# A change to a kernel

A Trainium2 kernel in raw Bass. Each change is traced through the code before it is run; then its result is given, and at the end why.

## The inputs

From the reference program:

~~~python
D_MODEL = 2048
BATCH = 1
SEQ = 256
DEPTH = 1
HEAD_DIM = 128
N_HEADS = D_MODEL // HEAD_DIM
N_FOX_HEADS = N_HEADS // 2
N_NSA_HEADS = N_HEADS - N_FOX_HEADS
NSA_GROUP = 4
NSA_KV_HEADS = N_NSA_HEADS // NSA_GROUP
D_MIX = (N_FOX_HEADS + N_NSA_HEADS) * HEAD_DIM
CMP_BLOCK = 32
CMP_STRIDE = 16
SLC_BLOCK = 64
SLC_TOPK = 16
WINDOW = 512
Q_BLOCK = 128
D_FF = -(-8 * D_MODEL // (3 * 256)) * 256
RMS_EPS = 1e-6
NEG_INF = -1e30
FORCE_SCORE = 1e9
FOX_W = N_FOX_HEADS * HEAD_DIM
NSA_W = N_NSA_HEADS * HEAD_DIM
KV_W = NSA_KV_HEADS * HEAD_DIM
IN_SPLITS = (FOX_W, FOX_W, FOX_W, N_FOX_HEADS, NSA_W, KV_W, KV_W, KV_W, KV_W, KV_W, KV_W, 3 * N_NSA_HEADS)
IN_WIDTH = sum(IN_SPLITS)
N_ATTN_HEADS = 8
ATTN_WIDTH = N_ATTN_HEADS * HEAD_DIM
N_CONV_GROUPS = 8
CONV_CH = N_CONV_GROUPS * HEAD_DIM
MIX_WIDTH = ATTN_WIDTH + CONV_CH
IN_COLS = 3 * ATTN_WIDTH + 2 * CONV_CH
CONV_K = 31
MOBA_BLOCK = 256
MOBA_TOPK = 3
Q_CHUNK = 128
N_MOD = 6
LN_EPS = 1e-5
NEG_INF_2 = -1e30
def setup_inputs(seed=0):
    out = dict(first_inputs(seed))
    for name, value in second_inputs(seed + 1).items():
        if name != "x":
            out[name + "_2"] = value
    return out
def setup_inputs(seed=0):
    import zlib
    import numpy as np
    out = dict(_drawn_inputs(seed))
    spreads = {}
    factors = {'attn_norm': 4.545,
     'fox_q_norm': 8.0,
     'fox_k_norm': 8.0,
     'nsa_q_norm': 8.0,
     'cmp_k_norm': 8.0,
     'slc_k_norm': 8.0,
     'win_k_norm': 8.0,
     'cmp_pos_k': 28.553,
     'cmp_pos_v': 7.786,
     'ffn_norm': 3.858,
     'mix_pre_g_2': 8.0,
     'mix_post_g_2': 181.127,
     'conv_b_2': 57.04,
     'conv_ln_g_2': 171.843,
     'conv_ln_b_2': 179.377,
     'ffn_pre_g_2': 182.105,
     'ffn_post_g_2': 200.0}
    for name, (base, spread) in spreads.items():
        noise = np.random.default_rng([zlib.crc32(name.encode()), seed]).standard_normal(out[name].shape)
        drawn = base * np.exp(spread * noise) if base else spread * noise
        out[name] = __import__('jax').numpy.asarray(drawn.astype(out[name].dtype))
    for name, factor in factors.items():
        out[name] = (out[name] * factor).astype(out[name].dtype)
    return out
~~~

## The kernel

This version passes the check below. Parts that the changes do not touch are left out, as marked.

~~~python
def build_two_blocks(nc, io, out):
# ... lines 2 to 7 stand in the diff
    AX = mybir.AxisListType
    P = 128
    T, D = io["x"].shape[1], io["x"].shape[2]
    TT = T // P
    KD = D // P
    FF = io["w_gate"].shape[2]
    HD = io["fox_q_norm"].shape[1]
# ... lines 15 to 19 left out
    KPU = 2
    NU = KD // KPU
# ... lines 22 to 25 left out
    CONV_K, CONV_CH = io["conv_w_2"].shape[1], io["conv_w_2"].shape[2]
# ... lines 27 to 59 left out
    S_IN1 = []
    prev = None
    for n0, cons in IN1:
        S_IN1.append(chunk("w_in", n0, "act", prev))
# ... lines 64 to 95 left out
    def ffn(tag, dst, ada_list, f, prev=None):
# ... lines 97 to 101 left out
        for g, n in enumerate(groups):
# ... lines 103 to 145 left out
            for p in range(2):
                a = [None, None]
                if al:
                    k_, c_, d_ = al.pop(0)
                    a = ada_pair(k_, c_, d_)
                for h in range(2):
                    m = 2 * p + h
                    steps.append(chunk("w_down" + tag, m * CW, "mid", prev, k0=4 * done, nu=kc // KPU, ada=a[h],
# ... lines 154 to 171 left out
    S_IN2 = []
# ... lines 173 to 183 left out
    for i, (n0, cons) in enumerate(IN2):
# ... lines 185 to 199 left out
        S_IN2.append(chunk("w_in_2", n0, "act", prev, conv=cv, products=prods))
# ... lines 201 to 204 left out
    S_FFN2, LAST_FFN2 = ffn("_2", "y", [None] + [("row2", 5 * D + q * CW, q * CW) for q in range(4)], 1)
    ROW_AT = {}
    for s_ in S_OUT1 + S_OUT2 + S_FFN2:
        for trip in range(s_.get("loop", 1)):
            for c_ in s_.get("body", [s_]):
                a_ = c_["ada"]
                if a_ and a_["half"] == 1:
                    ROW_AT[a_["row"] + trip] = a_["A"] + 8 * trip + 4
    assert sorted(ROW_AT) == list(range(n_row[0]))
    C_IN1 = len(S_IN1)
    LAST_C = {"in1": C_IN1, "out1": S_OUT1[-1]["C"] + 1, "ffn1": S_FFN1[-1]["C"] + 1,
              "in2": S_IN2[-1]["C"] + 1, "out2": S_OUT2[-1]["C"] + 1, "ffn2": S_FFN2[-1]["C"] + 1}
    LAST_U = {"ffn1": S_FFN1[-1]["U"] + S_FFN1[-1]["nu"], "ffn2": S_FFN2[-1]["U"] + S_FFN2[-1]["nu"], "in1": U_CMP, "out2": S_OUT2[-1]["U"] + NU, "in2": S_IN2[-1]["U"] + NU}
# ... lines 218 to 224 stand in the diff
    SQUARES += [(4, t, q) for t in range(TT) for q in range(2)]
    SQUARES += [(5, t, q) for q in range(D // CW) for t in range(TT)]
    SQ_AT = {key: n + 1 for n, key in enumerate(SQUARES)}
    TURNS = [c for _, c in IN1 if c[0] != "value"] + [c for _, c in IN2 if c[0] not in ("value", "keep_a")]
    NORMED = [c for _, c in IN1 if c[0] in ("normed", "kv")]
    consumer_of = {}
    def note(steps, last):
        for s in steps:
            for trip in range(s.get("loop", 1)):
                for c in s.get("body", [s]):
# ... lines 235 to 239 left out
    note(S_IN1, LAST1)
    note(S_OUT1, LAST_OUT1)
    note(S_FFN1, LAST_FFN1)
    note(S_IN2, LAST2)
    note(S_OUT2, LAST_OUT2)
    note(S_FFN2, LAST_FFN2)
    READ, n_free = {}, [0, 0]
    for C in range(len(consumer_of)):
# ... lines 248 to 266 left out
    with top:
# ... lines 268 to 276 left out
        x_res = sb("x_res", [P, TT, D])
# ... lines 278 to 296 left out
        raw = sb("raw", [P, RAW_SLOTS, KPU, CW])
        w_hi = sb("w_hi", [P, SPLIT_SLOTS, KPU, CW], F32R)
        w_lo = sb("w_lo", [P, SPLIT_SLOTS, KPU, CW], F32R)
        ysb = sb("ysb", [P, TT, CW])
        zsb = sb("zsb", [P, TT, CW])
# ... lines 302 to 308 left out
        norm_scale = sb("norm_scale", [P, 4, KD])
        norm_shift = sb("norm_shift", [P, 4, KD])
# ... lines 311 to 323 left out
        act_hi = sb("act_hi", [P, KD, T], F32R, right, "right")
# ... lines 325 to 405 left out
        bank = [top.enter_context(nc.psum_tensor(f"bank{i}", [P, CW], F32)) for i in range(8)]
        def acc(C):
            return [bank[2 * (C % 2)], bank[2 * (C % 2) + 1]]
        TURN = [bank[4], bank[5]]
        MISC = [bank[6], bank[7]]
# ... lines 411 to 423 left out
        xn_ready_a, xn_ready_d, xn_turned, full_ready = (sem("xn_ready_a"), sem("xn_ready_d"), sem("xn_turned"),
                                                         sem("full_ready"))
        y_gated, small_folded = sem("y_gated"), sem("small_folded")
        act_hi_done, act_lo_done = sem("act_hi_done"), sem("act_lo_done")
# ... lines 428 to 460 left out
        diag_made, rs_spread = sem("diag_made"), sem("rs_spread")
# ... lines 462 to 464 left out
        def wait_read(eng, C, r=None):
# ... lines 466 to 515 left out
        def _(sp):
            sp.dma_start(rows0[0:KD, :], ROWS0[0][0]).then_inc(gain_loaded, 16)
            for i, (n0, n1) in enumerate(zip(X_CUTS, X_CUTS[1:])):
# ... lines 519 to 521 left out
                if i < RAW_SLOTS:
                    sp.dma_start(raw[:, i], W["w_in"][:, KPU * i:KPU * i + KPU, 0:CW]).then_inc(raw_loaded[i], 16)
# ... lines 524 to 539 left out
            def ada_load(c, r, i):
# ... lines 541 to 548 left out
                sp.dma_start(ada_raw[:, unit % 2], W["ada_w_2"][:, k:k + KPU, bass.ds(n0, CW)]).then_inc(
# ... lines 550 to 554 left out
            def load(c, r):
                for u in range(c["nu"]):
# ... lines 557 to 562 left out
                    sp.dma_start(raw[:, R % RAW_SLOTS], W[c["w"]][:, k:k + KPU, bass.ds(n0, CW)]).then_inc(
# ... lines 564 to 580 left out
            for u in range(RAW_SLOTS):
                slot_free(c0["R"] + u, None, 0)
                sp.dma_start(raw[:, (c0["R"] + u) % RAW_SLOTS],
                             W["w_out"][:, KPU * u:KPU * u + KPU, 0:CW]).then_inc(
                    raw_loaded[(c0["R"] + u) % RAW_SLOTS], 16)
            def load_out1(c, r):
                if c is c0:
                    sp.wait_ge(scored, FOX_H)
                    for u in range(c["nu"]):
                        R = c["R"] + u
                        if u >= RAW_SLOTS:
                            slot_free(R, r, 0)
                            sp.dma_start(raw[:, R % RAW_SLOTS],
                                         W["w_out"][:, KPU * u:KPU * u + KPU, 0:CW]).then_inc(
# ... lines 595 to 609 left out
            for h in range(2):
                sp.wait_ge(x_out, h + 1)
                sp.dma_start(out[0, 0:P, h * D // 2:(h + 1) * D // 2],
                             x_res[:, 0, h * D // 2:(h + 1) * D // 2]).then_inc(out_stored, 16)
            for n, (c0, c1) in enumerate(((0, 1024), (1024, 1536), (1536, D))):
                sp.wait_ge(x_out, 3 + n)
                sp.dma_start(out[0, P:T, c0:c1], x_res[:, 1, c0:c1]).then_inc(out_stored, 16)
            sp.wait_ge(out_stored, 16 * 5)
        @block.gpsimd
        def _(pool):
            n = [0]
            def link(ins):
                n[0] += 1
                ins.then_inc(chain_p, 1)
                pool.wait_ge(chain_p, n[0])
# ... lines 625 to 630 left out
            pool.memset(norm_shift[:, 0:2, :], 0.0).then_inc(tables_made, 1)
# ... lines 632 to 693 left out
            for half in range(2):
                pool.wait_ge(turn_out_a, TURNS.index(("glu", half)) + 1)
                pool.wait_ge(turn_out_d, TURNS.index(("glu", half)) + 1)
                for g in [g for g in CONV_POOL if g // 4 == half]:
                    pool.tensor_scalar(convT[:, g, :], uT[:, g, 0:T], conv_w_cols[:, g, 0:1], cols[:, 86 + g:87 + g],
                                       ALU.mult, ALU.add).then_inc(conv_pool, 1)
# ... lines 700 to 715 left out
        def _(pe):
            pe.wait_ge(ident_made, 1)
            pe.wait_ge(gain_loaded, 16)
            pe.transpose(MISC[0][:, 0:KD], rows0[0:KD, :], ident[0:KD, 0:KD]).then_inc(gain_turned, 1)
            def turn_params():
                pe.wait_ge(gain_ready, 1)
                pe.wait_ge(params_loaded, 16 * N_PARAM)
                pe.transpose(MISC[0][:, 0:110], rows0[0:110, :], ident[0:110, 0:110])
                pe.transpose(MISC[0][:, 128:192], rows1[:, :], ident[0:64, 0:64])
                for g in range(CONV_G):
                    ins = pe.transpose(MISC[1][:, 32 * g:32 * g + CONV_K], conv_rows[:, g * P:(g + 1) * P],
                                       ident[0:CONV_K, 0:CONV_K])
                ins.then_inc(cols_turned, 1)
            def turn_x(i):
# ... lines 730 to 734 left out
                if i >= 2:
                    pe.wait_ge(act_hi_done, i - 1)
                    pe.wait_ge(act_lo_done, i - 1)
                for c in range(KPU):
                    k = KPU * j + c
                    for t in range(TT):
                        ins = pe.transpose(TURN[i % 2][:, (c * TT + t) * P:(c * TT + t + 1) * P],
                                           x_res[:, t, k * P:(k + 1) * P], ident[:, :])
                ins.then_inc(xn_turned, 1)
            def early_gemm(c):
                turn_x(0)
                turn_x(1)
# ... lines 747 to 753 stand in the diff
                elif c is S_IN1[3]:
                    gemm(c, r, after=small_gemm)
                elif c is S_IN1[SMALL_OUT + 2]:
                    gemm(c, r, after=lambda u: cum_gemm() if u == 6 else None)
                elif c is S_IN1[-1]:
                    gemm(c, r, after=lambda u: first_scores(0) if u == NU - 2 else None)
                else:
                    gemm(c, r)
            def out1_gemm(c, r):
                if c is S_OUT1[3]:
                    gemm(c, r, after=lambda u: turn_x(NU + u) if u < 6 else None)
                else:
                    gemm(c, r)
            def turn_raw(n, u):
# ... lines 768 to 773 stand in the diff
                        ins = pe.transpose(TURN[i % 2][:, (c * TT + t) * P:(c * TT + t + 1) * P],
                                           x_res[:, t, k * P:(k + 1) * P], ident[:, :])
                ins.then_inc(xn_turned, 1)
            def first_gemm(c, n):
                if n == 2:
# ... lines 779 to 787 stand in the diff
                        turn_raw(n, u + 2)
                gemm(c, None, lambda u: pe.wait_ge(act_hi_done, n * NU + u + 1), after)
            def small_gemm(u):
                if u == 0:
                    pe.wait_ge(ws_split, 1)
                    pe.wait_ge(cols_ready, 2)
                for kk in range(KPU):
                    k = KPU * u + kk
                    st = ws[:, k, :, :].rearrange("p s n -> p (s n)")
                    pe.matmul(MISC[0][0:2 * N_SMALL, 0:T], st, act_hi[:, k, :], start=(k == 0), stop=False)
                    ins = pe.matmul(MISC[0][0:2 * N_SMALL, 0:T], st, act_lo[:, k, :], start=False,
# ... lines 799 to 801 left out
            def cum_gemm():
                pe.wait_ge(spread_made, 1)
                pe.wait_ge(small_out, 1)
                for g in range(2):
                    st = [spread[:, t, g, :, :].rearrange("p a m -> p (a m)") for t in range(TT)]
                    o = MISC[0][:, g * T:(g + 1) * T]
# ... lines 808 to 811 left out
            def small_fold():
                pe.wait_ge(small_folded, 1)
                for t in range(TT):
                    for part in range(2):
                        ins = pe.matmul(MISC[0][:, t * N_SMALL:(t + 1) * N_SMALL],
                                        ysb[0:2 * N_SMALL, 0, t * P:(t + 1) * P],
# ... lines 818 to 820 left out
            def consume(prev, C, r):
                if prev is None or prev[0] in ("value", "keep_a", "add", "gate"):
                    return
                if prev[0] == "up":
# ... lines 825 to 828 left out
                    for t in range(TT):
                        for c in range(HPC):
                            ins = pe.transpose(TURN[t][:, c * P:(c + 1) * P], zsb[:, t, c * P:(c + 1) * P], ident[:, :])
                        ins.then_inc(h_turned, 1)
                    return
                i = TURNS.index(prev)
# ... lines 835 to 840 left out
                    pe.wait_ge(turn_out_d, i)
                k = NSA_G if prev[0] == "kv" else HPC
                for t in range(TT):
                    for c in range(k):
                        ins = pe.transpose(TURN[t][:, c * P:(c + 1) * P], ysb[:, t, c * P:(c + 1) * P], ident[:, :])
                ins.then_inc(turned, 1)
            def products(c, r, u, tiles):
# ... lines 848 to 854 stand in the diff
                        for t in tiles:
                            ins = pe.matmul(A_[t][:, :], a[:, k, t * P:(t + 1) * P], w[:, s, kk, :],
                                            start=(k == 0 and a is hi and w is w_hi),
                                            stop=(stop and k == KPU * nu - 1))
                    return ins
                pe.wait_ge(hi_done, at(U + 1, r, 2 * nu))
                if n is not None:
# ... lines 862 to 868 stand in the diff
                    for t in tiles:
                        h_, l_ = hi[:, k, t * P:(t + 1) * P], lo[:, k, t * P:(t + 1) * P]
                        pe.matmul(A_[t][:, :], h_, w_hi[:, s, kk, :], start=(k == 0), stop=False)
                        pe.matmul(A_[t][:, :], l_, w_hi[:, s, kk, :], start=False, stop=False)
                pe.wait_ge(lo_done, at(U + 1, r, 2 * nu))
                return part(hi, w_lo, stop=True)
            def gemm(c, r, before=lambda u: None, after=lambda u: None, units=None):
                C, nu = c["C"], c["nu"]
                by_tile = {TAIL["C"]: SPLIT_SLOTS}.get(C, 1) if C in BY_TILE else 0
                for u in units or range(nu):
                    if u == 0:
                        if c is S_OUT1[0] or c is S_OUT2[0]:
                            pe.wait_ge(reduced, 2 * (N_JOB1 if c is S_OUT1[0] else len(JOBS)))
                        if C >= 2:
                            wait_read(pe, C - 2, r)
                    if c.get("first") == "mix1":
                        pe.wait_ge(o_lo, KPU * (u + 1))
                    if c.get("first") == "mix2" and u < NU - CONV_G // KPU:
                        pe.wait_ge(o_lo, N_OUT_1 + KPU * (u + 1))
                    if c.get("first") == "mix2" and u >= NU - CONV_G // KPU:
                        pe.wait_ge(ln_lo, 1 if u < NU - CONV_G // KPU // 2 else 2)
                    if c.get("first") == "ffn":
                        pe.wait_ge(mid_lo_done, 2 * (c["pairs"] - (0 if u >= nu - 2 else 1)))
                    before(u)
                    if u < nu - by_tile:
                        products(c, r, u, range(TT)).then_inc(parts_used, 1)
                    elif u == nu - by_tile:
                        for uu in range(u, nu):
                            ins = products(c, None, uu, [0])
                        ins.then_inc(half_done, 1)
                        for uu in range(u, nu):
                            products(c, None, uu, [1]).then_inc(parts_used, 1)
                    after(u)
                    if u == min(4, nu - 4):
                        consume(c["prev"], C, r)
                    if c is S_IN1[SMALL_OUT] and u == 6:
                        small_fold()
                    if u == 2 and (c is MOD_AT or c is S_IN2[1]):
                        half = 0 if c is MOD_AT else 1
                        w_cols = N_MOD * CW // 32
                        pe.wait_ge(quads_made, 1)
                        pe.wait_ge(cmp_pT_out, 1)
                        pe.wait_ge(ada_cols, (half + 1) * N_MOD)
                        pe.matmul(MISC[0][:, 0:w_cols], quads[:, :], col_part[:, half * w_cols:(half + 1) * w_cols],
                                  start=True, stop=True).then_inc(mods_summed, 1)
# ... lines 914 to 979 left out
            def compressed(i):
                if i == 2:
                    compress(1, (0, 1))
                    pe.wait_ge(kc_n, 1)
                    pe.transpose(MISC[0][:, T:T + 64], kcn[:, :], ident[0:64, 0:64]).then_inc(kc_turned, 1)
# ... lines 985 to 1002 left out
                if i == 10:
                    pe.wait_ge(cmp_p, 1)
                    for hh in range(2):
                        for t in range(TT):
                            src = cmp_prob[:, t * NSA_H + hh * 4:t * NSA_H + hh * 4 + 4, :].rearrange(
                                "p h n -> p (h n)")
                            ins = pe.transpose(MISC[0][:, (hh * TT + t) * P:(hh * TT + t + 1) * P], src, ident[:, :])
                    ins.then_inc(cmp_pT, 1)
                if i in (N_JOB1, N_JOB1 + 1):
                    gemm(S_OUT1[0], None, units=[i - N_JOB1])
# ... lines 1013 to 1015 left out
            gemm(S_OUT1[0], None, units=range(2, NU))
            run(S_OUT1[1:], pe, out1_gemm)
            gemm(S_FFN1[0], None, lambda u: pe.wait_ge(act_lo_done, NU + u + 1),
                 lambda u: turn_x(NU + u + 4) if u in (2, 3) else None)
            run(S_FFN1[1:], pe, gemm)
            first_gemm(S_IN2[0], 2)
            run(S_IN2[1:-1], pe, gemm)
            gemm(S_IN2[-1], None, after=lambda u: first_scores(N_JOB1) if u == NU - 2 else None)
            def mean_sum():
                pe.wait_ge(conv_pool, N_POOL_CONV)
                pe.wait_ge(conv_dve, len(early) + len(late))
                for g in range(CONV_G):
                    ins = pe.matmul(MISC[0][:, 0:T], ones[:, :], convT[:, g, :], start=(g == 0),
                                    stop=(g == CONV_G - 1))
                ins.then_inc(ln_sum, 1)
            def layer_norm(i):
                if i == N_JOB1 + 4:
                    pe.wait_ge(ln_sq, 1)
                    for g in range(CONV_G):
                        ins = pe.matmul(MISC[1][:, 0:T], ones[:, :], conv_sq[:, g, :], start=(g == 0),
                                        stop=(g == CONV_G - 1))
                    ins.then_inc(ln_var, 1)
                if i in (len(JOBS), len(JOBS) + 1):
                    gemm(S_OUT2[0], None, units=[i - len(JOBS)])
# ... lines 1040 to 1042 left out
            gemm(S_OUT2[0], None, units=range(2, NU))
            run(S_OUT2[1:], pe, gemm)
            first_gemm(S_FFN2[0], 3)
            run(S_FFN2[1:], pe, gemm)
        @block.scalar
        def _(act):
            chain = [0]
            def link(ins):
                chain[0] += 1
                ins.then_inc(chain_a, 1)
                act.wait_ge(chain_a, chain[0])
            def square(i, t, q, src):
                unused = zsb[:, 0:2, :].rearrange("p a b -> p (a b)") if i == 4 else ysb[:, 0, :]
# ... lines 1056 to 1059 left out
            def root(i):
                act.wait_ge(ms_ready, i + 1)
                act.activation(std[:, i, :], mean_sq[:, i, :], ACT.Sqrt, bias=consts[:, 0:1],
                               scale=1.0 / D).then_inc(std_ready, 1)
            def last_square(prev, C, t):
# ... lines 1065 to 1071 left out
                else:
                    if t == 0:
                        act.wait_ge(last_added, 1 if dst == "x" else 2)
                    else:
                        wait_read(act, C - 1)
                    d = x_res if dst == "x" else y_acc
                    square(i, t, q, d[:, t, q * CW:(q + 1) * CW])
# ... lines 1079 to 1089 stand in the diff
                for u in range(2, NU):
                    if u + 1 < NU:
                        split(c, None, units=[u + 1])
                    norm_hi(u)
            def tile_hi(i):
                act.wait_ge(xn_turned, i + 1)
                for c in range(KPU):
                    k = KPU * (i % NU) + c
                    ins = act.activation(act_hi[:, k, :], TURN[i % 2][:, c * T:(c + 1) * T], ACT.Copy,
                                         scale=norm_scale[:, i // NU, k:k + 1])
                ins.then_inc(act_hi_done, 1)
            def load_small(part):
                o, n0, n1 = ((o_ff, 0, FOX_H), (o_gt, FOX_H, N_SMALL))[part]
# ... lines 1103 to 1111 stand in the diff
                        load_small(1)
                    if c is S_IN1[0] and u in (5, 7) or c is S_IN1[1] and u in (0, 1):
                        q = {5: 0, 7: 1, 0: 2, 1: 3}[u]
                        act.wait_ge(x_loaded[q + 1], 32)
                        square(0, 0, q, x_res[:, 0, q * CW:(q + 1) * CW])
                    if c is S_IN1[1] and u == 2:
                        root(0)
                        act.wait_ge(rstd_ready, 1)
                    if c is S_IN1[2] and u == 2:
                        act.wait_ge(small_loaded, 32)
                        act.activation(ws[:, :, 0, :], w_small[:, :, :], ACT.Copy).then_inc(ws_split_hi, 1)
                    if c is S_IN1[1] and u == 7:
                        act.wait_ge(cols_ready, 3)
                split(c, r, before, after=after)
            def out1_split(c, r):
                split(c, r, after=lambda u: tile_hi(NU + u - 4) if c is S_OUT1[3] and u >= 4 else None)
            def ffn1_split(c):
                def after(u):
                    if u < 2:
                        tile_hi(NU + u + 4)
                    if u >= 6:
                        tile_hi(NU + u)
# ... lines 1134 to 1136 left out
                split(c, None, after=after)
            def pre(prev, C, r):
# ... lines 1139 to 1142 left out
                if kind == "gate":
# ... lines 1144 to 1146 left out
                    for t in range(TT):
                        g = rstd[:, 1, t:t + 1] if q < FF // CW else 1.0
                        act.activation(ysb[:, t, :], A_[t][:, :], ACT.Silu, scale=g).then_inc(sig_ready, 1)
                elif kind == "add" and prev[4] is not None:
                    _, dst, n, how, i = prev
                    for t in range(TT):
                        if how == "gated_copy":
                            square(i, t, n, A_[t][:, :])
                        else:
                            wait_read(act, C - 1)
                            d = x_res if dst == "x" else y_acc
                            square(i, t, n, d[:, t, n * CW:(n + 1) * CW])
                elif kind == "value":
                    for t in range(TT):
                        ins = act.activation(vals[prev[1]][:, t, prev[2]:prev[2] + HPC, :].rearrange("p h d -> p (h d)"),
                                             A_[t][:, :], ACT.Copy, scale=rstd[:, 0, t:t + 1] if prev[1] == "fv" else 1.0)
# ... lines 1163 to 1171 left out
                elif kind == "glu":
                    for t in range(TT):
                        act.activation(zsb[:, t, :], A_[t][:, :], ACT.Sigmoid).then_inc(glu_sig, 1)
                elif kind == "plain":
                    i = TURNS.index(prev)
                    if i >= 1:
                        act.wait_ge(turned, i)
                    for t in range(TT):
                        ins = act.activation(ysb[:, t, :], A_[t][:, :], ACT.Copy,
                                             scale=rstd[:, 0, t:t + 1] if prev[1] == "kcvc" else 1.0)
                        if t == TT - 1:
                            ins.then_inc(free, 1)
                elif kind in ("normed", "kv"):
                    k = HPC if kind == "normed" else NSA_G
                    m = NORMED.index(prev)
# ... lines 1187 to 1196 left out
                    act.activation(head_std[:, :], head_ss[:, :], ACT.Sqrt, bias=consts[:, 0:1],
                                   scale=1.0 / HD).then_inc(head_std_ready, 1)
            def post(prev, C, r):
                if prev is None or prev[0] in ("value", "keep_a", "add", "gate"):
                    return
                if prev[0] == "up":
                    q = prev[1]
                    k0 = at(prev[2], r, 4)
                    for t in range(TT):
                        act.wait_ge(h_turned, at(2 * q + t + 1, r, 2))
                        act.activation(mid_hi[:, bass.ds(k0, 4), t * P:(t + 1) * P],
                                       TURN[t][:, :].rearrange("p (k t) -> p k t", t=P), ACT.Copy).then_inc(
# ... lines 1209 to 1213 left out
            def product(n):
                k, g = PRODUCTS[n]
                if n == 0 or g // 4 != PRODUCTS[n - 1][1] // 4:
                    act.wait_ge(turn_out_a, TURNS.index(("glu", g // 4)) + 1)
                    act.wait_ge(turn_out_d, TURNS.index(("glu", g // 4)) + 1)
                if n >= N_TMP:
                    act.wait_ge(conv_pool, adds_through(n - N_TMP))
                act.activation(conv_tmp[:, n % N_TMP, :], uT[:, g, k:k + T], ACT.Copy,
                               scale=conv_w_cols[:, g, k:k + 1]).then_inc(conv_prod, 1)
            def split(c, r, before=lambda u: None, units=None, after=lambda u: None):
                prods = list(c.get("products", []))
                for u in units or range(c["nu"]):
# ... lines 1226 to 1240 left out
                    if c is S_IN1[SMALL_OUT + 1] and u == 6:
                        act.wait_ge(lf_d, 1)
                        link(act.activation(lf[:, 2], lf[:, 1], ACT.Exp, scale=-1.0))
                        act.activation(lf[:, 3], lf[:, 2], ACT.Ln, bias=consts[:, 2:3]).then_inc(lf_a, 1)
                        act.activation(gate_e[:, :, :], small[:, :, FOX_H:], ACT.Exp, scale=-1.0).then_inc(gate_exp, 1)
# ... lines 1246 to 1250 left out
            def attend(j0, j1, probT, row_min, row_sum, hook=lambda i: None):
                for i in range(j0, j1 + 3):
                    if i < j1:
                        for t, c0, n in ((0, 0, P), (1, P, T)):
# ... lines 1255 to 1257 left out
                            act.activation(prob_of(i)[:, c0:c0 + n], cost_of(i)[:, c0:c0 + n], ACT.Exp,
                                           bias=row_min[:, i % 2, t:t + 1], scale=-1.0,
# ... lines 1260 to 1276 left out
            def compressed(i):
                if i == 1:
# ... lines 1279 to 1282 left out
                    act.activation(kc_ss[:, 1:2], kc_ss[:, 0:1], ACT.Sqrt, bias=consts[0:64, 0:1],
                                   scale=1.0 / HD).then_inc(kc_std, 1)
                if i == 7:
                    act.wait_ge(cmp_shift, 1)
                    act.activation(cmp_prob[:, :, :], cmp_cost[:, :, :], ACT.Exp, scale=-1.0).then_inc(cmp_exp, 1)
                if i == 11:
                    act.wait_ge(cmp_pT, 1)
                    act.activation(cmp_probT[:, :, :].rearrange("p h t -> p (h t)"), MISC[0][:, :],
# ... lines 1291 to 1298 left out
            split(S_IN2[0], None, units=range(EARLY_HEAD))
# ... lines 1300 to 1302 left out
            first_split(S_IN2[0], 2)
            run(S_IN2[1:], act, split)
            def layer_norm(i):
# ... lines 1306 to 1311 left out
                if i == len(JOBS):
                    act.wait_ge(ln_var, 1)
                    act.activation(conv_rs[:, :], MISC[1][:, 0:T], ACT.Sqrt, bias=consts[:, 1:2],
                                   scale=1.0 / CONV_CH).then_inc(ln_std, 1)
# ... lines 1316 to 1318 left out
            def conv_hi(half):
                g0, g1 = half * CONV_G // 2, (half + 1) * CONV_G // 2
                act.wait_ge(ln_y, half + 1)
                for g in range(g0, g1):
                    act.activation(convT[:, g, :], convT[:, g, :], ACT.Silu, bias=cols[:, 102 + g:103 + g],
                                   scale=cols[:, 94 + g:95 + g]).then_inc(ln_silu, 1)
# ... lines 1325 to 1333 left out
            split(S_FFN2[0], None, units=range(EARLY_HEAD))
# ... lines 1335 to 1337 left out
            for t in range(TT):
                for q in range(2):
                    act.wait_ge(x_new, 2 * t + q + 1)
                    square(4, t, q, x_res[:, t, q * D // 2:(q + 1) * D // 2])
            root(4)
            first_split(S_FFN2[0], 3)
            run(S_FFN2[1:], act, split)
            root_table()
            for t in range(TT):
                last_square(LAST_FFN2, LAST_C["ffn2"], t)
                act.wait_ge(ms_end, t + 1)
                act.activation(std[:, 5, t:t + 1], mean_sq[:, 5, t:t + 1], ACT.Sqrt, bias=consts[:, 0:1],
                               scale=1.0 / D).then_inc(std_end, 1)
        @block.vector
        def _(dve):
            chain = [0]
            def link(ins):
                chain[0] += 1
                ins.then_inc(chain_d, 1)
                dve.wait_ge(chain_d, chain[0])
            def mean_root(i):
                n = 2 if i == 4 else D // CW
                dve.wait_ge(ss_act, SQ_AT[i, 0 if i == 0 else TT - 1, n - 1])
                dve.tensor_reduce(mean_sq[:, i, :], sq_sum[:, i, :, 0:n], AX.X, ALU.add).then_inc(ms_ready, 1)
                dve.wait_ge(std_ready, i + 1)
                dve.reciprocal(rstd[:, i, :], std[:, i, :]).then_inc(rstd_ready, 1)
                dve.wait_ge(rstd_ready, i + 1)
            def first_split(c, n):
# ... lines 1366 to 1375 stand in the diff
                    ins.then_inc(full_ready, 1)
                def low(u):
                    i = n * NU + u
                    dve.wait_ge(full_ready, i - 2 * NU + 1)
                    dve.wait_ge(act_hi_done, i + 1)
                    for cc in range(KPU):
                        k = KPU * u + cc
                        ins = dve.scalar_tensor_tensor(act_lo[:, k, :], zsb[:, i % 2, cc * T:(cc + 1) * T],
                                                       norm_shift[:, n, k:k + 1], act_hi[:, k, :].bitcast(F32),
                                                       ALU.add, ALU.subtract)
                    ins.then_inc(act_lo_done, 1)
                for t in range(TT):
# ... lines 1388 to 1395 stand in the diff
                if n == 2:
                    split(c, None, units=[1])
# ... lines 1398 to 1403 stand in the diff
                        split(c, None, units=[u + 1])
                    low(u)
            def tile_lo(i):
                dve.wait_ge(xn_turned, i + 1)
                dve.wait_ge(act_hi_done, i + 1)
                for c in range(KPU):
                    k = KPU * (i % NU) + c
                    ins = dve.scalar_tensor_tensor(act_lo[:, k, :], TURN[i % 2][:, c * T:(c + 1) * T],
                                                   norm_scale[:, i // NU, k:k + 1], act_hi[:, k, :].bitcast(F32),
                                                   ALU.mult, ALU.subtract)
                ins.then_inc(act_lo_done, 1)
            def gather(u):
                kind, blk, src = ((0, blk_k, "kc"), (1, blk_v, "vc"))[u // 4]
                g, j = u // 2 % 2, u % 2
                n = TURNS.index(("plain", "kcvc", 0)) + 1
                dve.wait_ge(turn_out_a, n)
                dve.wait_ge(turn_out_d, n)
                tok = heads[src][:, g, CMP_STRIDE * j:CMP_STRIDE * (j + N_CMP)].rearrange(
                    "p (n l) -> p l n", l=CMP_STRIDE)
                pc = pos_cols[:, kind * CMP_BLOCK + 16 * j:kind * CMP_BLOCK + 16 * j + 16]
                dve.tensor_tensor(blk[:, 16 * j:16 * j + 16, 32 * g:32 * g + N_CMP], tok,
# ... lines 1425 to 1433 stand in the diff
                        dve.wait_ge(x_loaded[q + 1], 32)
                        link(dve.tensor_tensor_reduce(zsb[:, 1, :], x_q, x_q, 1.0, 0.0, ALU.mult, ALU.add,
                                                      sq_sum[:, 0, 1, q:q + 1]))
                    if c is S_IN1[1] and u == 2:
                        mean_root(0)
                    if c is S_IN1[1] and u == 6:
                        dve.wait_ge(cols_turned, 1)
                        dve.tensor_copy(cols[:, 0:110], MISC[0][:, 0:110]).then_inc(cols_ready, 1)
                        dve.tensor_copy(pos_cols[:, :], MISC[0][:, 128:192])
                        dve.tensor_copy(conv_w_cols[:, :, 0:CONV_K],
                                        MISC[1][:, 0:32 * CONV_G].rearrange("p (g k) -> p g k", k=32)[
                                            :, :, 0:CONV_K]).then_inc(cols_ready, 1)
                        dve.wait_ge(cols_ready, 2)
                        link(dve.tensor_scalar(q_gain[:, 0:1], cols[:, 80:81], -SCALE, None, ALU.mult))
                        link(dve.tensor_scalar(q_gain[:, 1:2], cols[:, 82:83], -SCALE, None, ALU.mult))
                        dve.tensor_copy(norm_scale[:, 1, :], cols[:, KD:2 * KD]).then_inc(cols_ready, 1)
                        dve.wait_ge(cols_ready, 3)
                    if c is S_IN1[2] and u == 2:
# ... lines 1452 to 1455 left out
                    if c is S_IN1[-2]:
                        gather(u)
                    if c is S_IN1[2] and u == 4:
# ... lines 1459 to 1461 left out
                split(c, r, before, after)
            def out1_split(c, r):
                split(c, r, after=lambda u: tile_lo(NU + u - 4) if c is S_OUT1[3] and u >= 4 else None)
            def ffn1_split(c):
                def after(u):
                    if u < 2:
                        tile_lo(NU + u + 4)
                    if u >= 6:
                        tile_lo(NU + u)
                    if u == 5:
                        mean_root(1)
                split(c, None, after=after)
            def pre(prev, C, r):
# ... lines 1475 to 1478 left out
                if kind == "up":
# ... lines 1480 to 1483 left out
                    for t in range(TT):
                        if q < FF // CW:
                            ins = dve.scalar_tensor_tensor(zsb[:, t, :], A_[t][:, :], rstd[:, 1, t:t + 1], ysb[:, t, :],
                                                           ALU.mult, ALU.mult)
                        else:
                            ins = dve.tensor_tensor(zsb[:, t, :], A_[t][:, :], ysb[:, t, :], ALU.mult)
                        ins.then_inc(h_ready, 1)
                    return
                if kind == "add":
                    _, dst, n, how, i = prev
                    d = x_res if dst == "x" else y_acc
                    cols_n = slice(n * CW, (n + 1) * CW)
                    for t in range(TT):
                        o = d[:, t, cols_n]
                        if how == "gated_copy":
                            dve.wait_ge(ss_act, SQ_AT[i, t, n])
                            ins = dve.tensor_tensor(o, A_[t][:, :], gate_row1[:, cols_n], ALU.mult)
# ... lines 1501 to 1506 left out
                    if how == "gated_sum":
                        for t in range(TT):
                            dve.wait_ge(ss_act, SQ_AT[i, t, n])
                            o = d[:, t, cols_n]
                            dve.tensor_tensor(o, o, gate_row2[:, cols_n], ALU.mult).then_inc(y_gated, 1)
# ... lines 1512 to 1530 left out
                elif kind == "glu":
                    i = TURNS.index(prev)
                    dve.wait_ge(turned, i)
                    for t in range(TT):
                        dve.wait_ge(glu_sig, 2 * prev[1] + t + 1)
                        dve.tensor_tensor(ysb[:, t, :], zsb[:, t, :], a_keep[:, t, :], ALU.mult).then_inc(glu_ready, 1)
            def post(prev, C, r):
# ... lines 1538 to 1549 left out
                dve.wait_ge(turned, TURNS.index(prev) + 1)
                keep(dve, prev, 1, lambda o, s, g: dve.tensor_scalar(o, s, g, None, ALU.mult), turn_out_d)
            conv_n, conv_at = [0], {}
            def conv_step(k, g):
                if k == 0:
                    dve.wait_ge(turn_out_a, TURNS.index(("glu", g // 4)) + 1)
                    dve.wait_ge(turn_out_d, TURNS.index(("glu", g // 4)) + 1)
# ... lines 1557 to 1569 left out
            def ada_step(c, r, i):
# ... lines 1571 to 1573 left out
                for kk in range(KPU):
                    k = a["half"] * 8 + 2 * i + kk
                    w = ada_raw[:, unit % 2, kk, :]
                    cc = c_act[:, k:k + 1]
# ... lines 1578 to 1596 left out
            def ada_keep(a, r):
# ... lines 1598 to 1602 left out
                dve.tensor_tensor(o, ada_row[:, :], o, ALU.mult).then_inc(ada_out, 1)
# ... lines 1604 to 1614 left out
            def split(c, r, before=lambda u: None, after=lambda u: None, units=None):
                nu = c["nu"]
                conv = list(c.get("conv", []))
                for u in units or range(nu):
# ... lines 1619 to 1643 left out
                    if c is S_IN1[SMALL_OUT + 1] and u == 3:
                        dve.wait_ge(small_mm, 2)
                        dve.tensor_tensor(small[:, :, :], MISC[0][:, 0:TT * N_SMALL].rearrange("p (t n) -> p t n", t=TT),
                                          rstd[:, 0, :].unsqueeze(2).to_broadcast([P, TT, N_SMALL]),
                                          ALU.mult).then_inc(small_out, 1)
                    if u == 3:
                        pre(c["prev"], c["C"], r)
                    if c is S_IN1[SMALL_OUT] and u == 3:
                        dve.wait_ge(small_mm, 1)
                        dve.tensor_copy(ysb[0:2 * N_SMALL, 0, 0:T], MISC[0][0:2 * N_SMALL, 0:T]).then_inc(
                            small_folded, 1)
                    if c is S_IN1[SMALL_OUT + 1] and u == 3:
# ... lines 1656 to 1658 left out
                        dve.scalar_tensor_tensor(lf[:, 1], lf[:, 0], -1.0, lf[:, 0], ALU.mult, ALU.max).then_inc(lf_d, 1)
                        link(dve.tensor_scalar(lf[:, 4], lf[:, 0], 0.0, None, ALU.min))
                    if c is S_IN1[SMALL_OUT + 3] and u == 1:
                        dve.wait_ge(cum_summed, 1)
                        dve.tensor_copy(cumT[:, :, :].rearrange("p g t -> p (g t)"), MISC[0][:, :]).then_inc(
# ... lines 1664 to 1682 left out
            def attend(j0, j1, row_min, row_sum, row_inv, hook=lambda i: None):
                for i in range(j0, j1 + 4):
# ... lines 1685 to 1699 left out
                    if j0 < i <= j1:
# ... lines 1701 to 1707 left out
                        for t, c0, n in ((0, 0, P), (1, P, T)):
                            dve.tensor_scalar(prob_of(j)[:, c0:c0 + n], prob_of(j)[:, c0:c0 + n],
                                              row_inv[:, j % 2, t:t + 1], None, ALU.mult).then_inc(scaled, 1)
# ... lines 1711 to 1740 left out
            def gated_add():
                for t in range(TT):
                    for h in range(2):
                        cols_h = slice(h * D // 2, (h + 1) * D // 2)
                        dve.scalar_tensor_tensor(x_res[:, t, cols_h], y_acc[:, t, cols_h], rstd[:, 3, t:t + 1],
                                                 x_res[:, t, cols_h], ALU.mult, ALU.add).then_inc(x_new, 1)
                dve.wait_ge(x_new, 2 * TT)
            def gated_out(t, c0, c1):
                dve.scalar_tensor_tensor(x_res[:, t, c0:c1], y_acc[:, t, c0:c1], rstd[:, 5, t:t + 1],
                                         x_res[:, t, c0:c1], ALU.mult, ALU.add).then_inc(x_out, 1)
            dve.wait_ge(gain_turned, 1)
            dve.tensor_copy(norm_scale[:, 0, :], MISC[0][:, 0:KD]).then_inc(gain_ready, 1)
# ... lines 1753 to 1756 left out
            def compressed(i):
                early_split(S_OUT1[0], i, N_JOB1)
                if i == 2:
                    dve.wait_ge(kc_std, 1)
                    link(dve.reciprocal(kc_ss[:, 2:3], kc_ss[:, 1:2]))
                    dve.tensor_scalar(kcn[:, :], MISC[0][0:64, 0:HD], kc_ss[:, 2:3], None, ALU.mult).then_inc(kc_n, 1)
                if i == 3:
                    dve.wait_ge(kc_turned, 1)
                    dve.tensor_scalar(kcmpT[:, :], MISC[0][:, T:T + 64], cols[:, 83:84], None, ALU.mult).then_inc(
                        kc_ready, 1)
                    dve.wait_ge(cmp_used, 8)
                    dve.tensor_copy(vcn[:, :], MISC[1][0:64, 0:HD]).then_inc(vc_n, 1)
                if i == 5:
                    dve.wait_ge(vc_spread, 1)
                    dve.tensor_copy(vcmp[:, :, :], MISC[0][:, 0:NSA_G * HD].rearrange("p (g d) -> p g d", d=HD)).then_inc(
# ... lines 1772 to 1787 left out
                if i == 9:
# ... lines 1789 to 1793 left out
                    dve.tensor_tensor(cmp_prob[:, :, :], cmp_prob[:, :, :],
                                      cmp_min[:, :].unsqueeze(2).to_broadcast([P, TT * NSA_H, 32]),
                                      ALU.mult).then_inc(cmp_p, 1)
# ... lines 1797 to 1809 left out
            def layer_norm(i):
# ... lines 1811 to 1820 left out
                if i == len(JOBS) + 1:
                    dve.wait_ge(ln_d, 2)
                    for half in range(2):
                        part = convT[:, half * CONV_G // 2:(half + 1) * CONV_G // 2, :]
                        dve.tensor_tensor(part, part, conv_rs[:, :].unsqueeze(1).to_broadcast([P, CONV_G // 2, T]),
                                          ALU.mult).then_inc(ln_y, 1)
# ... lines 1827 to 1851 left out
            for t in range(TT):
                last_add(LAST_FFN2, LAST_C["ffn2"], t)
                dve.wait_ge(ss_act, SQ_AT[5, t, 3])
                dve.tensor_tensor(y_acc[:, t, q3], y_acc[:, t, q3], gate_row2[:, q3], ALU.mult).then_inc(y_gated, 1)
# ... lines 1856 to 1888 left out
~~~

## The check

Each version is built for the chip and then run in the instruction-level simulator with its race detector on. The run must end, and the outputs must be finite and agree with the reference within bounds. A version can fail by a data race, a semaphore race, a deadlock, NaN or inf, wrong values, a read of memory that it has not written, or a refusal by the build. The simulator fills memory that was never written with NaN and refuses most reads of bytes that still belong to an earlier tile.

## Change 1, to the kernel above

~~~diff
--- before.py
+++ after.py
@@ -2,6 +2,7 @@
     import concourse.bass as bass
     from concourse import mybir
     from contextlib import ExitStack
+    import itertools
     F32, F32R = mybir.dt.float32, mybir.dt.float32r
     ACT = mybir.ActivationFunctionType
     ALU = mybir.AluOpType
@@ -218,7 +219,7 @@
     TAIL = S_FFN2[-1]
     assert TAIL["ada"] is None and TAIL["first"] is None
     BY_TILE = {S_FFN1[-1]["C"]: 1, S_OUT2[-1]["C"]: 2, TAIL["C"]: 3}
-    HEADS = (S_IN2[0]["C"], S_FFN2[0]["C"])
+    HEADS = {S_IN1[0]["C"]: 0, S_IN2[0]["C"]: 2 * NU, S_FFN2[0]["C"]: 3 * NU}
     EARLY_HEAD = 3
     SQUARES = [(0, 0, q) for q in range(D // CW)]
     SQUARES += [(i, t, q) for i in (1, 2, 3) for q in range(D // CW) for t in range(TT)]
@@ -747,7 +748,7 @@
                 def after(u):
                     if u + 2 < NU:
                         turn_x(u + 2)
-                gemm(c, None, lambda u: pe.wait_ge(act_lo_done, u + 1), after)
+                gemm(c, None, lambda u: pe.wait_ge(act_hi_done, u + 1), after)
             def in1_gemm(c, r):
                 if c is S_IN1[1]:
                     gemm(c, r, after=lambda u: turn_params() if u == 2 else None)
@@ -768,6 +769,8 @@
                 i = n * NU + u
                 if u >= 2:
                     pe.wait_ge(full_ready, i - 2 * NU - 1)
+                if u in (2, 3):
+                    pe.wait_ge(act_hi_done, i - 1)
                 for c in range(KPU):
                     k = KPU * u + c
                     for t in range(TT):
@@ -779,9 +782,14 @@
                     wait_read(pe, S_FFN1[-1]["C"])
                 else:
                     pe.wait_ge(x_new, 2 * TT)
-                turn_raw(n, 0)
-                turn_raw(n, 1)
                 pe.wait_ge(diag_made, n - 1)
+                for u in range(2):
+                    for c_, t in itertools.product(range(KPU), range(TT)):
+                        k = KPU * u + c_
+                        ins = pe.matmul(TURN[u][:, (c_ * TT + t) * P:(c_ * TT + t + 1) * P],
+                                        x_res[:, t, k * P:(k + 1) * P], ysb[:, 1, t * P:(t + 1) * P], start=True,
+                                        stop=True)
+                    ins.then_inc(xn_turned, 1)
                 pe.matmul(MISC[1][:, 0:T], ones[:, :], ysb[:, 1, 0:T], start=True, stop=True).then_inc(rs_spread, 1)
                 def after(u):
                     if u + 2 < NU:
@@ -848,7 +856,7 @@
                 hi, lo = (act_hi, act_lo) if c["st"] == "act" else (mid_hi, mid_lo)
                 A_, nu, U = acc(c["C"]), c["nu"], c["U"] + u
                 s = U % SPLIT_SLOTS
-                n = HEADS.index(c["C"]) + 2 if c["C"] in HEADS else None
+                n = HEADS.get(c["C"])
                 def part(a, w, stop=False):
                     for kk in range(KPU):
                         k = KPU * u + kk
@@ -862,7 +870,7 @@
                     part(hi, w_hi)
                     pe.wait_ge(lo_done, U + 1)
                     part(hi, w_lo)
-                    pe.wait_ge(act_lo_done, n * NU + u + 1)
+                    pe.wait_ge(act_lo_done, n + u + 1)
                     return part(lo, w_hi, stop=True)
                 for kk in range(KPU):
                     k = KPU * u + kk
@@ -1079,11 +1087,18 @@
             def first_split(c, n):
                 def norm_hi(u):
                     i = n * NU + u
-                    act.wait_ge(full_ready, i - 2 * NU + 1)
+                    if u < 2:
+                        act.wait_ge(xn_turned, i + 1)
+                    else:
+                        act.wait_ge(full_ready, i - 2 * NU + 1)
                     for cc in range(KPU):
                         k = KPU * u + cc
-                        ins = act.activation(act_hi[:, k, :], zsb[:, i % 2, cc * T:(cc + 1) * T], ACT.Identity,
-                                             bias=norm_shift[:, n, k:k + 1])
+                        if u < 2:
+                            ins = act.activation(act_hi[:, k, :], TURN[i % 2][:, cc * T:(cc + 1) * T], ACT.Identity,
+                                                 bias=norm_shift[:, n, k:k + 1], scale=norm_scale[:, n, k:k + 1])
+                        else:
+                            ins = act.activation(act_hi[:, k, :], zsb[:, i % 2, cc * T:(cc + 1) * T], ACT.Identity,
+                                                 bias=norm_shift[:, n, k:k + 1])
                     ins.then_inc(act_hi_done, 1)
                 norm_hi(0)
                 norm_hi(1)
@@ -1103,9 +1118,11 @@
                 act.dma_start(w_small[:, :, n0:n1], W["w_in"][:, :, o:o + n1 - n0]).then_inc(small_loaded, 16)
             def in1_split(c, r):
                 def before(u):
-                    if c is S_IN1[0]:
+                    if c is S_IN1[0] and u > 0:
                         tile_hi(u)
                 def after(u):
+                    if c is S_IN1[0] and u == 0:
+                        tile_hi(u)
                     if c is S_IN1[0] and u == 6:
                         load_small(0)
                     if c is S_IN1[1] and u == 5:
@@ -1366,10 +1383,15 @@
                 def scale(u):
                     i = n * NU + u
                     dve.wait_ge(xn_turned, i + 1)
-                    dve.wait_ge(act_hi_done, i - 1)
+                    dve.wait_ge(act_hi_done, i + 1 if u < 2 else i - 1)
                     dve.wait_ge(act_lo_done, i - 1)
                     for cc in range(KPU):
                         k = KPU * u + cc
+                        if u < 2:
+                            ins = dve.tensor_scalar(zsb[:, i % 2, cc * T:(cc + 1) * T],
+                                                    TURN[i % 2][:, cc * T:(cc + 1) * T], norm_scale[:, n, k:k + 1],
+                                                    None, ALU.mult)
+                            continue
                         ins = dve.scalar_tensor_tensor(zsb[:, i % 2, cc * T:(cc + 1) * T],
                                                        TURN[i % 2][:, cc * T:(cc + 1) * T], norm_scale[:, n, k:k + 1],
                                                        ysb[:, 1, T:2 * T], ALU.mult, ALU.mult)
@@ -1388,8 +1410,6 @@
                     ins = dve.tensor_scalar(ysb[:, 1, t * P:(t + 1) * P], ident[:, :],
                                             rstd[:, 2 if n == 2 else 4, t:t + 1], None, ALU.mult)
                 ins.then_inc(diag_made, 1)
-                dve.wait_ge(rs_spread, n - 1)
-                link(dve.tensor_copy(ysb[:, 1, T:2 * T], MISC[1][:, 0:T]))
                 scale(0)
                 scale(1)
                 low(0)
@@ -1398,6 +1418,8 @@
                 low(1)
                 if n == 2:
                     split(c, None, units=[2])
+                dve.wait_ge(rs_spread, n - 1)
+                link(dve.tensor_copy(ysb[:, 1, T:2 * T], MISC[1][:, 0:T]))
                 for u in range(2, NU):
                     scale(u)
                     if u + 1 < NU:
@@ -1425,9 +1447,11 @@
                                   pc.unsqueeze(2).to_broadcast([P, 16, N_CMP]), ALU.add).then_inc(blk_ready, 1)
             def in1_split(c, r):
                 def before(u):
-                    if c is S_IN1[0]:
+                    if c is S_IN1[0] and u > 0:
                         tile_lo(u)
                 def after(u):
+                    if c is S_IN1[0] and u == 0:
+                        tile_lo(u)
                     if c is S_IN1[0] and u in (5, 7) or c is S_IN1[1] and u in (0, 1):
                         q = {5: 0, 7: 1, 0: 2, 1: 3}[u]
                         x_q = x_res[:, 1, q * CW:(q + 1) * CW]
~~~

### Trace

1. The diff in order.
 - `import itertools` is a Python import only.
 - `HEADS` becomes a dict from chunk to offset: S_IN1[0] to 0, S_IN2[0] to 2*NU = 16, S_FFN2[0] to 24 (NU = 16/2 = 8).
 - `early_gemm` waits on `act_hi_done` instead of `act_lo_done`.
 - `turn_raw` adds a wait on `act_hi_done` for u = 2, 3.
 - `first_gemm` replaces two raw turns with eight matmuls by the diagonal in `ysb[:, 1]`, into TURN[0] and TURN[1] (banks 4, 5).
 - `products` looks up `HEADS.get` and waits `act_lo_done` at n + u + 1.
 - ACT `norm_hi` for u < 2 reads TURN directly, with `norm_scale` as scale.
 - ACT `in1_split` moves `tile_hi(0)` behind the split of unit 0.
 - DVE `scale` for u < 2 waits `act_hi_done` i + 1 and uses `tensor_scalar`.
 - The copy of MISC[1] (bank 7) into `ysb[:, 1, T:2T]` moves behind `low(1)`.
 - DVE `in1_split` moves `tile_lo(0)` in the same way.

2. Does offset 0 fall through a truth test? The guard is `if n is not None:`, so n = 0 takes the head path. S_IN1[0] unit 0 waits `hi_done`, runs `part(hi, w_hi)`, waits `lo_done` at U + 1, runs `part(hi, w_lo)`, waits `act_lo_done` ≥ 1, then runs `part(lo, w_hi, stop=True)`. The start flag holds only for k = 0 with `hi` and `w_hi`, once per bank, so the sum keeps its three terms. For S_IN2[0] the last unit waits 16 + 7 + 1 = 24, and for S_FFN2[0] it waits 32, the values that the old formula gave.

3. Is `act_hi` covered in S_IN1[0]? The hook waits `act_hi_done` ≥ u + 1 before each unit: 1, 4 and 8 for u = 0, 3, 7. `act_lo` is read only in the last part, behind its own wait. `turn_x(i)` for i ≥ 2 waits both counters at i - 1, so bank 4 is not rewritten by i = 2 before the ACT and DVE reads of i = 0.

4. Can the moved tile work deadlock? ACT now does split 0, `tile_hi(0)`, `tile_hi(1)`, split 1. DVE does split 0, `tile_lo(0)`, `tile_lo(1)`, split 1. Split 0 on DVE needs the high weights, which ACT makes first. `tile_lo(0)` needs xn_turned 1 and act_hi_done 1. PE has issued turns 0 and 1 before its gemm. After unit 0 it issues turn 2, for which `tile_hi(2)` waits. At u = 7 nothing further is turned. No step waits on a later one. The wait of ACT for `gain_ready` stands in unprinted lines, but it was never inside the printed `before` or `tile_hi`, and the move puts the read later.

5. The matmul in `first_gemm`: the Trainium skill's page on TensorE gives `lhsT.T @ rhs`. lhsT is `x_res[:, t, k*P:(k+1)*P]` (128 tokens by 128 columns) and rhs is the diagonal of rstd, 128 by 128. The output at (column, token) is x[token, column] * rstd[token]. That is the transposed, normalised block. Both operands are F32 in SBUF and the output is 128 columns in one bank. Four `start=True` matmuls share one bank; the PSUM page says that this flag clears bits and not data, and none of the four accumulates later. Values of the other three survive.

6. Who writes the diagonal before this read? `ins.then_inc(diag_made, 1)` follows both t writes on DVE, and PE waits `diag_made` ≥ n - 1: 1 for n = 2, 2 for n = 3. The `x_res` waits stay in front (`wait_read` or `x_new` 2*TT). TURN gets its first write later than before.

7. Counters on xn_turned: each u of the new loop increments once, so 17 and 18 for n = 2, and 25 and 26 for n = 3. ACT `norm_hi(0)` waits i + 1 = 17. Does ACT lose an order it used to get through `full_ready`?
 - Old PE reads of `act_hi` precede the turn matmuls in PE order, and the skill states that matmuls complete in program order.
 - `norm_scale[:, n]` is a new ACT read. Its writer is unprinted. Between the diagonal and the old `scale(0)` DVE had waits on rs_spread, the copy's link, xn_turned, act_hi_done and act_lo_done, and none was a wait for parameters from another producer. Whatever made `norm_scale` safe for DVE therefore came before `diag_made`, and the chain diag_made, PE, xn_turned carries it to ACT. `norm_shift` goes the same way.

8. Bank collisions on TURN. ACT reads bank 4 (u = 0), then bank 5. DVE `scale(0)` waits act_hi_done ≥ 17, after the ACT read of bank 4; `scale(1)` waits 18. While DVE reads bank 4, ACT is on bank 5. PE writes bank 4 again in `turn_raw(n, 2)`, behind full_ready ≥ 1 and act_hi_done ≥ 17. `turn_raw(n, 3)` waits full_ready 2 and act_hi_done 18. For n = 3 these are 9, 25 and 10, 26. For u = 4 it waits full_ready 3: only DVE reads TURN from u = 2, so one counter suffices.

9. zsb. `scale(0)` writes slot 0 as TURN * norm_scale without rstd, which is right since the diagonal already holds it. `low(0)` waits full_ready and adds the shift, then subtracts `act_hi`: the residual is correct. ACT does not read zsb for u < 2. `scale(2)` waits act_lo_done 17, so `low(0)` has read slot 0. `scale(4)` waits act_hi_done 19 and act_lo_done 19, covering `norm_hi(2)`. The scratch write of `square(4, ...)` into zsb precedes through ss_act in `mean_root`.

10. The moved copy. `ysb[:, 1, T:2T]` is first read in `scale(2)`, after the copy and its link. Its source, bank 7, is written by PE after the turns, and rs_spread ≥ n - 1 guards it. Might PE overwrite bank 7 meanwhile? Printed writers of MISC[1] are `turn_params`, `layer_norm` and the rs matmul; the printed sum at S_IN2[1] goes to MISC[0]. None falls inside the head chunk. DVE splits of units 1 and 2 skip `pre`, which needs u == 3.

11. Cycle check for n = 2. DVE makes the diagonal; PE turns, increments 17 and 18, spreads, then waits act_hi_done 17. ACT does `norm_hi(0)` and `norm_hi(1)` with no DVE wait. DVE runs `scale(0)`, `scale(1)`, `low(0)`, split 1, `low(1)`, split 2, copy. PE unit 0 needs act_lo_done 17 from `low(0)`, then turns u = 2, on which `scale(2)` waits. ACT split 4 needs a weight slot from PE unit 0, already reachable. The chain closes at u = 7 the same way.

12. Operand rules: the ACT read from PSUM with [P, 1] scale and bias is the affine form the ScalarE page allows. `tensor_scalar` has one PSUM input and an SBUF output. The legality holds.

13. Weighing. No fault was followed to its end. The riskiest new access is the ACT read of TURN beside DVE, closed by `dve.wait_ge(act_hi_done, i + 1 if u < 2 else i - 1)` and, towards PE, by the head gemm's wait on `act_hi_done` before each unit, whose value the added wait in `turn_raw` repeats. What remains is the unprinted writer of `norm_scale[:, n]`. The forecast is that the version passes.

Verdict before the run: it passes the check (chance of passing: 90 in 100).

### Result

The version passed the check.

## Why change 1 passed

A near version failed with a data race:

~~~text
PsumBankConflict: PSUM bank conflict (core 0): DVE READ(bank4) and the earlier Activation READ(bank4) both use PSUM bank 4, partitions 0-31, and nothing orders them: the earlier instruction is Activation instruction #673 and engine DVE is only synchronized with Activation instructions through #671.
Prior Instruction I-15092 : ACT Activation out=[dt.float32r@act_hi_set+256:[[4096, 128], [1, 256]]] in=[dt.float32@bank4_set+256:[[512, 128], [1, 256]], dt.float32@norm_shift_set+33:[[64, 128], [1, 1]], dt.float32@norm_scale_set+33:[[64, 128], [1, 1]], 0] func=ActivationFunctionType.Identity  update:S[act_hi_done]++1
[cut]
~~~

From that version to this one:

~~~diff
--- before.py
+++ after.py
@@ -1384,5 +1384,5 @@
                     i = n * NU + u
                     dve.wait_ge(xn_turned, i + 1)
-                    dve.wait_ge(act_hi_done, i - 1)
+                    dve.wait_ge(act_hi_done, i + 1 if u < 2 else i - 1)
                     dve.wait_ge(act_lo_done, i - 1)
                     for cc in range(KPU):
~~~

The riskiest point is TURN in the first two units of a head. ACT used to read `zsb` there, behind `full_ready`; now `norm_hi(0)` and `norm_hi(1)` read banks 4 and 5 directly, the same banks that DVE's `scale(0)` and `scale(1)` read. `dve.wait_ge(act_hi_done, i + 1 if u < 2 else i - 1)` keeps them apart. For n = 2 it waits for 17 and 18, the increments of those two ACT units. From u = 2 on, ACT reads `zsb` again and i - 1 is enough.

The near version waited for i - 1, which is 15 for unit 0. Its message names a DVE read of bank 4 against an earlier Activation read with `norm_shift_set+33`. That is row 2, k = 1 (2 * 16 + 1), so the second activation of `norm_hi(0)`. DVE was synchronized only through #671, and the read is #673.

The deciding rule stands in the message and on the PSUM page: two engines may not use one bank and quadrant at once, reads included. Towards PE, the head gemm's `pe.wait_ge(act_hi_done, n * NU + u + 1)` before each unit holds back the rewrite of each bank until ACT has read it; `pe.wait_ge(act_hi_done, i - 1)` in `turn_raw` repeats the same values. What happens without that wait is not run.

On a chip. No chip run of this version is shown, and a pass in the simulator leaves that open.

The trace in hindsight. Step 8 decided it: it pairs the ACT and DVE reads of banks 4 and 5 and closes them with 17 for bank 4 and 18 for bank 5, the exact waits that the near version lacks. The recount gives the same values, among them 9 and 25, then 10 and 26, in `turn_raw` for n = 3. Step 7 inferred the order of the `norm_scale` writer, and step 4 assumed where the `gain_ready` wait stands; both rest on left-out lines. The pass settles both for the checker, and also the doubt about the moved copy from bank 7.

To carry over. When an engine's read is moved from an SBUF copy to the PSUM bank itself, check that every other engine using that bank afterwards, readers included, is ordered after the new read, as here by a wait on `act_hi_done`, and recount the wait value for each unit that takes the new path.
